# A change to a kernel

A Trainium2 kernel in raw Bass. Each change is traced through the code before it is run; then its result is given, and at the end why.

## The inputs

From the reference program:

~~~python
D_MODEL = 1024
BATCH = 1
SEQ = 512
DEPTH = 2
GRID_W = 64
CTX_LEN = 256
N_BRANCH = 3
MIX_W = 512
HEAD_DIM = 64
N_HEADS = MIX_W // HEAD_DIM
CONV_WIDTH = 3
D_DECAY_LORA = 64
D_AAA_LORA = 64
D_GATE_LORA = 128
NA_ROWS = 8
NA_COLS = 16
D_FF = -(-(8 * D_MODEL) // (3 * 256)) * 256
ROPE_THETA = 10000.0
EPS = 1e-6
LN_X_EPS = 64e-5
NEG_INF = -1e30
C_CONV = 3 * MIX_W
C_RWKV = 3 * MIX_W + D_DECAY_LORA + D_AAA_LORA
C_ATTN = 3 * MIX_W
C_GATE = N_BRANCH * D_MODEL
D_IN = C_CONV + C_RWKV + D_GATE_LORA + C_ATTN + C_GATE
IN_SPLITS = [C_CONV, C_CONV + C_RWKV, C_CONV + C_RWKV + D_GATE_LORA, C_CONV + C_RWKV + D_GATE_LORA + C_ATTN]
RWKV_SPLITS = [MIX_W, 2 * MIX_W, 3 * MIX_W, 3 * MIX_W + D_DECAY_LORA]
kernel_name = 'hybrid_conv_rwkv7_natten_dit'
_drawn_inputs = setup_inputs
def setup_inputs(seed: int = 0) -> dict:
    key = jax.random.key(seed)
    ks = jax.random.split(key, 26)
    f32 = jnp.float32
    def nrm(k, shape, s):
        return s * jax.random.normal(k, shape, f32)
    return {
        'x': nrm(ks[0], (BATCH, SEQ, D_MODEL), 1.0),
        'c': nrm(ks[1], (BATCH, D_MODEL), 1.0),
        'ctx': nrm(ks[2], (BATCH, CTX_LEN, D_MODEL), 1.0),
        'c_ctx': nrm(ks[3], (D_MODEL,), 1.0),
        'w_ada': nrm(ks[4], (DEPTH, D_MODEL, 6 * D_MODEL), D_MODEL ** -0.5),
        'b_ada': nrm(ks[5], (DEPTH, 6 * D_MODEL), 0.01),
        'norm_g': 1.0 + nrm(ks[6], (DEPTH, 4, D_MODEL), 0.05),
        'w_in': nrm(ks[7], (DEPTH, D_MODEL, D_IN), D_MODEL ** -0.5),
        'conv_w': nrm(ks[8], (DEPTH, CONV_WIDTH, MIX_W), CONV_WIDTH ** -0.5),
        'rwkv_mu': jax.random.uniform(ks[9], (DEPTH, 2, C_RWKV), f32, 0.0, 1.0),
        'rwkv_w0': jax.random.uniform(ks[10], (DEPTH, 2, MIX_W), f32, -6.0, 0.0),
        'rwkv_w2': nrm(ks[11], (DEPTH, 2, D_DECAY_LORA, MIX_W), 0.1 * D_DECAY_LORA ** -0.5),
        'rwkv_a0': nrm(ks[12], (DEPTH, 2, MIX_W), 0.1),
        'rwkv_a2': nrm(ks[13], (DEPTH, 2, D_AAA_LORA, MIX_W), 0.5 * D_AAA_LORA ** -0.5),
        'rwkv_kk': 0.85 + nrm(ks[14], (DEPTH, MIX_W), 0.05),
        'rwkv_ka': 1.0 + nrm(ks[15], (DEPTH, MIX_W), 0.05),
        'rwkv_rk': nrm(ks[16], (DEPTH, N_HEADS, HEAD_DIM), 0.1),
        'rwkv_g2': nrm(ks[17], (DEPTH, D_GATE_LORA, MIX_W), D_GATE_LORA ** -0.5),
        'lnx_g': 1.0 + nrm(ks[18], (DEPTH, MIX_W), 0.05),
        'lnx_b': nrm(ks[19], (DEPTH, MIX_W), 0.01),
        'na_rpb': nrm(ks[20], (DEPTH, N_HEADS, 2 * NA_ROWS - 1, 2 * NA_COLS - 1), 0.1),
        'w_up': nrm(ks[21], (DEPTH, N_BRANCH, MIX_W, D_MODEL), MIX_W ** -0.5),
        'w_o': nrm(ks[22], (DEPTH, D_MODEL, D_MODEL), D_MODEL ** -0.5),
        'w_ffn_in': nrm(ks[23], (DEPTH, D_MODEL, 2 * D_FF), D_MODEL ** -0.5),
        'w_ffn_out': nrm(ks[24], (DEPTH, D_FF, D_MODEL), D_FF ** -0.5),
    }
def setup_inputs(seed=0):
    import zlib
    import numpy as np
    out = dict(_drawn_inputs(seed))
    spreads = {}
    factors = {'rwkv_w2': 8.0, 'rwkv_a0': 5.367, 'lnx_g': 6.225, 'lnx_b': 46.086, 'na_rpb': 24.054}
    for name, (base, spread) in spreads.items():
        noise = np.random.default_rng([zlib.crc32(name.encode()), seed]).standard_normal(out[name].shape)
        drawn = base * np.exp(spread * noise) if base else spread * noise
        out[name] = __import__('jax').numpy.asarray(drawn.astype(out[name].dtype))
    for name, factor in factors.items():
        out[name] = (out[name] * factor).astype(out[name].dtype)
    return out
~~~

## The kernel

This version passes the check below. Parts that the changes do not touch are left out, as marked.

~~~python
import math
from contextlib import ExitStack
import numpy as np
import concourse.bass as bass
from concourse import mybir
D, SEQ, CTX, DEPTH, MIX, HD, FF = 1024, 512, 256, 2, 512, 64, 2816
P = 128
T = CTX + SEQ
GW, GR = 64, SEQ // 64
NROW, NCOL = 8, 16
KD, KM, NJ = D // P, MIX // P, FF // P
HP = MIX // P
CHUNK = 64
NBLK = T // P
# ... lines 15 to 67 left out
class Count:
    def __init__(self, sem, passes=1, per=1, primed=0):
        self.sem, self.passes, self.per, self.primed = sem, passes, per, primed
        self.total = primed + passes * per
    def ready(self, use, i, k=1):
        return i * self.per + (use * self.total + self.primed + k)
    def free(self, use, i, k=1):
        return i * self.per + (use * self.total + k)
def program(nc, a, debug=None):
# ... lines 77 to 82 left out
    with ctx:
        def sb(name, n):
            return ctx.enter_context(nc.sbuf_tensor(name, [P, n], F))
        def sem(name):
            return ctx.enter_context(nc.semaphore(name))
        side_dram, gates_dram, ddx_dram = a["side_dram"], a["gates_dram"], a["ddx_dram"]
        glob = sb("glob", 4 * P)
        IDENT, MEAN_D, SAME, PERM = [glob[:, j * P:(j + 1) * P] for j in range(4)]
# ... lines 91 to 106 left out
        with nc.sbuf_tensor("arena", [P, NA_], F) as arena:
# ... lines 108 to 110 left out
        win_hi = ctx.enter_context(nc.sbuf_tensor("branch_weights_high", [P, 3 * 8 * P], R))
# ... lines 112 to 116 left out
        banks = ctx.enter_context(nc.psum_tensor("banks", [P, 8 * 512], F))
        bank = [banks[:, i * 512:(i + 1) * 512] for i in range(8)]
# ... lines 119 to 123 left out
        class Carve:
            def __init__(self, at):
                self.at = at
            def __call__(self, n):
                self.at += n
                assert self.at <= NA_, self.at
                return arena[:, self.at - n:self.at]
        BR = arena[:, 0:3 * HP * T].rearrange("p (n k t) -> p n k t", n=3, k=HP)
# ... lines 132 to 186 left out
        before, sofar = {}, [0] * 4
# ... lines 188 to 313 left out
        def opening_pe(pe):
# ... lines 315 to 320 left out
            def columns(i):
# ... lines 322 to 324 left out
                ada_columns(ROWS0, 4, bank[1 + 2 * (i % 2)]).then_inc(ada_cols.sem, 1)
# ... lines 326 to 334 left out
        def opening_dve(dve):
            for i in range(4):
                dve.wait_ge(ada_prod.sem, ada_prod.ready(0, i))
                nc.vector.tensor_copy(ROWS0, bank[2 * (i % 2)][:, :]).then_inc(ada_moved.sem, 1)
                dve.wait_ge(ada_cols.sem, ada_cols.ready(0, i))
                add_bias(0, i * 4, 4, bank[1 + 2 * (i % 2)][:, 0:8]).then_inc(ada_copy.sem, 1)
# ... lines 341 to 355 left out
        def scales(dve, l, which):
            for n in which:
                part, is_scale = [(1, True), (2, False), (4, True), (5, False)][n]
                g = vec[:, V_NG + n * KD:V_NG + (n + 1) * KD].unsqueeze(2).to_broadcast([P, KD, 2])
                nc.vector.scalar_tensor_tensor(out=DER[l][:, n], in0=MOD[l][:, part * KD:(part + 1) * KD, :], scalar=1.0 if is_scale else 0.0,
                                               in1=g, op0=ALU.add, op1=ALU.mult)
# ... lines 362 to 370 left out
        def rms_act(act, use, segs):
# ... lines 372 to 376 left out
            nc.scalar.activation(NRS[:, lo:T], NRS[:, lo:T], ACT.Exp, scale=-0.5).then_inc(rs_made, 1)
# ... lines 378 to 392 left out
        def evict_and_square(act, l, half, use, k, ps, dst, segs, reuse):
            for s in segs:
                gain = ders[l][:, (half * 2 + 1) * KD * 2 + k * 2 + s:(half * 2 + 1) * KD * 2 + k * 2 + s + 1]
                nc.scalar.activation(dst[:, SEGS[s][0]:SEGS[s][1]], ps[s], ACT.Copy, scale=gain)
# ... lines 397 to 404 left out
        def of_norm(half):
            return (MIX_HI, MIX_LO) if half == 0 else (HX_HI, HX_LO)
        def affine(use, half, k, s):
            i = half * 2 * KD * 2 + k * 2 + s
            j = half * 3 * KD * 2 + k * 2 + s
            return ders[use // 2][:, i:i + 1], mods[use // 2][:, j:j + 1]
        def rest_dve(dve, use, half, k, lo):
# ... lines 412 to 415 left out
            high, rest = of_norm(half)
            nc.vector.tensor_tensor(rest[:, k, lo:T], WHOLE[half][k % 4][:, lo:T], high[:, k, lo:T], ALU.subtract).then_inc(norm_rest.sem, 1)
        def norm_dve(dve, use, half, segs):
            lo = SEGS[segs[0]][0]
            dve.wait_ge(rs_made, 2 * use + 1)
            for k in range(KD):
# ... lines 422 to 424 left out
                nc.vector.tensor_tensor(NTMP[half][k % 2][:, lo:T], RES[:, k, lo:T], NRS[:, lo:T], ALU.mult).then_inc(ap_scaled.sem, 1)
                if k % 2 == 0:
                    dve.drain()
                    for s in segs:
                        gain, shift = affine(use, half, k, s)
                        last = nc.vector.tensor_scalar(of_norm(half)[0][:, k, SEGS[s][0]:SEGS[s][1]], NTMP[half][k % 2][:, SEGS[s][0]:SEGS[s][1]], gain, shift, ALU.mult, ALU.add)
                    last.then_inc(norm_high["dve"].sem, 1)
                    dve.drain()
                if k:
                    rest_dve(dve, use, half, k - 1, lo)
            rest_dve(dve, use, half, KD - 1, lo)
            dve.drain()
        def norm_act(act, use, half, segs):
            for k in range(KD):
# ... lines 439 to 441 left out
                for s in segs:
                    gain, shift = affine(use, half, k, s)
                    last = nc.scalar.activation(WHOLE[half][k % 4][:, SEGS[s][0]:SEGS[s][1]], NTMP[half][k % 2][:, SEGS[s][0]:SEGS[s][1]], ACT.Identity, bias=shift, scale=gain)
                last.then_inc(norm_whole.sem, 1)
                if k % 2:
                    for s in segs:
                        gain, shift = affine(use, half, k, s)
                        last = nc.scalar.activation(of_norm(half)[0][:, k, SEGS[s][0]:SEGS[s][1]], NTMP[half][k % 2][:, SEGS[s][0]:SEGS[s][1]], ACT.Identity, bias=shift, scale=gain)
# ... lines 450 to 455 left out
        def add_dve(dve, use, half, segs, Y):
            lo = SEGS[segs[0]][0]
            dve.wait_ge(rs_made, 2 * use + 2)
            if half == 0:
                dve.wait_ge(resid_back, 16 * (use // 2 + 1))
            for k in range(KD + 1):
                if k < KD:
                    nc.vector.tensor_tensor(NTMP[half][k % 2][:, lo:T], Y[:, k, lo:T], NRS[:, lo:T], ALU.mult)
                if k:
                    nc.vector.tensor_tensor(RES[:, k - 1, lo:T], RES[:, k - 1, lo:T], NTMP[half][(k - 1) % 2][:, lo:T], ALU.add).then_inc(added.sem, 1)
                dve.drain()
        ZSEG = [(1, 1 + CTX), (2 + CTX, 2 + T)]
        def conv_step(dve, l, i, j):
# ... lines 469 to 473 left out
            for s in segs_of(l):
                (c0, c1), (z0, z1) = SEGS[s], ZSEG[s]
                w = [vec[:, bass.ds(i + (V_CW + k * HP), 1)] for k in range(3)]
                if j == 0:
                    nc.vector.tensor_tensor(ZP[:, z0:z1], tile(1, s), tile(2, s), ALU.mult)
                elif j == 1:
                    nc.vector.tensor_scalar(CA[:, c0:c1], ZP[:, z0:z1], w[1], None, ALU.mult)
                elif j < 4:
                    off, wk = ((-1, w[0]), (1, w[2]))[j - 2]
                    nc.vector.scalar_tensor_tensor(out=CA[:, c0:c1], in0=ZP[:, z0 + off:z1 + off], scalar=wk, in1=CA[:, c0:c1], op0=ALU.mult, op1=ALU.add)
                else:
                    last = nc.vector.tensor_tensor(BR[:, 0, bass.ds(i, 1), c0:c1].rearrange("p a t -> p (a t)"), tile(0, s), CA[:, c0:c1], ALU.mult)
            if j == 4:
                last.then_inc(conv_used.sem, 1)
        rw = Carve(2 * HP * T)
        RC = rw(22 * CHUNK + T)
        FIRST = RC[:, 0:4 * CHUNK].rearrange("p (h x t) -> p h x t", h=2, x=2)
        GMASK = RC[:, 4 * CHUNK:12 * CHUNK].rearrange("p (h x t) -> p h x t", h=2, x=4)
        KEEP_LEVEL = [RC[:, (12 + 2 * m) * CHUNK:(14 + 2 * m) * CHUNK] for m in range(5)]
        KEEP = RC[:, 22 * CHUNK:22 * CHUNK + T]
        RI = rw(5 * 2 * CHUNK).rearrange("p (b d t) -> p b d t", b=5, d=2)
# ... lines 495 to 503 left out
        TSEG = [(0, CTX), (CTX + 1, W1)]
# ... lines 505 to 511 left out
        STG = rw(2 * 10 * CHUNK).rearrange("p (j o t) -> p j o t", j=2, o=10)
        row_ws = Carve(NA_ - 9 * P)
        BROW = row_ws(P)
        ROWS = [slots[3][:, :], row_ws(8 * P)]
        NORM_AT = rw.at
        W_A, U_K, U_R, U_N, U_BK = 0, 1, (2, 3), 4, (5, 6)
        X1, TM, X0 = 0, 1, 2
        UA = [rw(2 * 7 * 2 * CHUNK) for _ in range(2)]
        UU = [[x[:, j * 14 * CHUNK:(j + 1) * 14 * CHUNK].rearrange("p (x h t) -> p x h t", x=7, h=2) for j in range(2)] for x in UA]
# ... lines 521 to 526 left out
        XS = [rw(2 * 6 * CHUNK) for _ in range(2)]
        XX = [x.rearrange("p (j h x t) -> p j h x t", j=2, h=2, x=3) for x in XS]
        GM = [[x[:, j * 6 * CHUNK:j * 6 * CHUNK + 4 * CHUNK].rearrange("p (d x t) -> p d x t", d=2, x=2) for j in range(2)] for x in XS]
        norm_ws = Carve(NORM_AT)
        NTMP.insert(0, [norm_ws(T) for _ in range(2)])
        WHOLE.insert(0, [norm_ws(T) for _ in range(4)])
        assert norm_ws.at <= rw.at <= NA_ - 9 * P
        def bonus(hq):
            return BR[:, 1, bass.ds(hq, 1), :].rearrange("p a t -> p (a t)")
# ... lines 536 to 561 left out
        def tile_out(l, g, s):
            return bank[6 + tile_bank(l, g, s)][:, 0:SEGS[s][1] - SEGS[s][0]]
# ... lines 564 to 588 left out
        PERIOD, LAG, NB = 15, 8, HP * NBLK
# ... lines 590 to 593 left out
        VISITS[TAIL] = start_of(NB - 1) + LIVE - LEAD - (HP - 1) * VISITS[BODY]
        FREE, AFTER = {PRO: 70, BODY: 0, TAIL: 0}, {PRO: 0, BODY: 0, TAIL: 14}
        LAST_OF_HEAD = start_of(NBLK - 1) + LIVE - 1 - LEAD
        class Chain:
            def __init__(self, block):
                self.block, self.live, self.visits, self.k = block, [], 0, 0
            def visit(self):
                if self.k < NB and start_of(self.k) == self.visits:
# ... lines 602 to 635 left out
        state_pe = Count(sem("chunk_states_multiplied"), HP * NBLK, 2)
# ... lines 637 to 670 left out
        def group_columns():
            return nc.tensor.matmul(bank[6][:, CTX:CTX + 2 * GROUP], BROW, pick[:, :], start=True, stop=True)
        def rows_pe(pe, c, banks_of):
# ... lines 674 to 677 left out
            ada_rows(ROWS[c % 2], bank[6][:, 0:P], c % GROUP).then_inc(rows_used[c % 2], 1)
            banks_of.busy[0] = (ada_taken, c + 1)
        def group_bias(q):
            add_bias(*group_place(q), GROUP, bank[6][:, CTX:CTX + 2 * GROUP])
        def rows_dve(dve, c):
            dve.wait_ge(rows_used[c % 2], c // 2 + 1)
            if c % GROUP == 0:
                if c:
                    group_bias(c // GROUP - 1)
                nc.vector.tensor_copy(BROW, bank[6][:, 0:P]).then_inc(ada_taken, 1)
            else:
                dve.drain()
                nc.vector.tensor_tensor(BROW, BROW, bank[6][:, 0:P], ALU.add).then_inc(ada_taken, 1)
# ... lines 691 to 703 left out
        def tile_rest(pool, l, g):
            pool.wait_ge(w_high.sem, w_high.ready(l, g))
            for half in (slice(0, 4 * P), slice(4 * P, 8 * P)):
                last = nc.gpsimd.tensor_tensor(slots_r[g % 3][:, half], slots[g % 3][:, half], weights_high(g)[:, half], ALU.subtract)
# ... lines 708 to 763 left out
        def lora_dve(dve, l):
            for z in [ZL] + ZR:
                nc.vector.memset(z, 0.0)
            nc.vector.memset(wide.rearrange("p (i t) -> p i t", t=W1)[:, :, CTX:CTX + 1], 0.0)
            for d in range(2):
                nc.vector.tensor_tensor(RI[:, 4, d], IDENT[:, 0:CHUNK], IDENT[:, CHUNK:P], ALU.add)
            dve.drain().then_inc(lora_mix, 1)
            dve.wait_ge(lora_copy, l + 1)
            for d in range(2):
# ... lines 773 to 777 left out
                for s in range(2):
                    (z0, z1), (c0, c1) = ZSEG[s], SEGS[s]
                    last = nc.vector.scalar_tensor_tensor(out=LD[:, d, c0:c1], in0=LD[:, d, c0:c1], scalar=vec[:, V_MUL + d:V_MUL + d + 1], in1=ZL[:, z0:z1],
                                                          op0=ALU.mult, op1=ALU.add)
                last.then_inc(lora_mix, 1)
            nc.vector.tensor_scalar(OMKA, vec[:, V_KA:V_KA + HP], -1.0, 1.0, ALU.mult, ALU.add)
# ... lines 784 to 789 left out
        def stage_pe(pe, l, st, hp, hq, chain):
# ... lines 791 to 815 left out
            def decay_and_rate(d):
# ... lines 817 to 820 left out
                for i, s in enumerate((1, 0)):
                    for x in range(2):
                        r, b = slice(64 * x, 64 * x + 64), 1 - x
                        at_bank.free(b)
                        nc.tensor.matmul(bank[6 + b][:, 0:SEGS[s][1] - SEGS[s][0]], SMALL[r, d * P:(d + 1) * P], LD[r, d, SEGS[s][0]:SEGS[s][1]],
# ... lines 826 to 937 left out
        def stage_act(act, l, st, hp, hq, chain):
# ... lines 939 to 965 left out
            def preparation():
                for d in range(2):
# ... lines 968 to 970 left out
                    for i, s in enumerate((1, 0)):
                        yield at(("both", s, d))
                        for x, dst, bias in ((0, TMP[3], V_W0), (1, TMP[5], V_A0)):
# ... lines 974 to 978 left out
                            nc.scalar.activation(dst[:, TSEG[s][0]:TSEG[s][1]], bank[7 - x][:, 0:SEGS[s][1] - SEGS[s][0]], ACT.Sigmoid,
# ... lines 980 to 985 left out
                    nc.scalar.activation(E3, E3, ACT.Exp, scale=-DECAY)
                    nc.scalar.activation(E2, TMP[4], ACT.Exp, scale=DECAY)
                    act.drain()
                    nc.scalar.activation(TMP[4], TMP[4], ACT.Exp, scale=-DECAY).then_inc(pre_act.sem, 1)
                    act.drain()
                    for (c0, c1), (k0, k1) in zip(TSEG, ((0, 4), (4, 12))):
                        last_tok = TMP[4][:, c0:c1].rearrange("p (c t) -> p c t", t=CHUNK)[:, :, CHUNK - 1 if d == 0 else 0]
# ... lines 993 to 998 left out
                    nc.scalar.activation(TMP[6], TMP[6], ACT.Exp, scale=-0.5).then_inc(pre_act.sem, 1)
            def readout():
# ... lines 1001 to 1010 left out
                for s in outs:
                    act.wait_ge(post_pe.sem, post_pe.ready(l, hp, 6 - s))
                    nc.scalar.activation(TMP[3][:, SEGS[s][0]:SEGS[s][1]], pair(6)[s], ACT.Ln, scale=1.0 / HD, bias=one[:, 1:2]).then_inc(post_act.sem, both_done)
                act.drain()
                nc.scalar.activation(TMP[3][:, lo:T], TMP[3][:, lo:T], ACT.Exp, scale=-0.5).then_inc(post_act.sem, 1)
# ... lines 1016 to 1027 left out
        def stage_dve(dve, l, st, hp, hq, chain):
# ... lines 1029 to 1037 left out
            def preparation():
# ... lines 1039 to 1054 left out
                def mixed(o, d, out):
                    c = tlo if o == 0 else 0
                    return nc.vector.scalar_tensor_tensor(out=out[:, c:], in0=out[:, c:], scalar=mu(d, o), in1=ZR[HEAD_TILE[o]][:, 1 + c:1 + W1], op0=ALU.mult, op1=ALU.add)
                for d in range(2):
# ... lines 1059 to 1071 left out
                    nc.vector.tensor_scalar(TMP[7], TMP[1], vec[:, bass.ds(hq + V_KK, 1)], None, ALU.mult).then_inc(pre_dve.sem, 1)
# ... lines 1073 to 1090 left out
                    for (t0, t1), (c0, c1) in zip(TSEG, SEGS):
                        sl = slice(None) if d == 0 else slice(None, None, -1)
                        nc.vector.tensor_tensor_scan(TMP[4][:, t0:t1][:, sl], KEEP[:, c0:c1], TMP[3][:, t0:t1][:, sl], 0.0, ALU.mult, ALU.add)
# ... lines 1094 to 1105 left out
                    assert g < at(("norm", d)), (st, hp, d, g, at(("norm", d)))
# ... lines 1107 to 1124 left out
                    nc.vector.tensor_scalar(TMP[3], TMP[5], vec[:, bass.ds(hq + V_KA, 1)], omka[:, bass.ds(hq, 1)], ALU.mult, ALU.add)
# ... lines 1126 to 1128 left out
                    nc.vector.tensor_tensor(TMP[1], TMP[1], TMP[3], ALU.mult).then_inc(pre_dve.sem, 1)
# ... lines 1130 to 1132 left out
                    nc.vector.tensor_tensor(TMP[7], TMP[7], TMP[6], ALU.mult)
# ... lines 1134 to 1144 left out
                    nc.vector.scalar_tensor_tensor(out=TMP[6][:, tlo:], in0=TMP[0][:, tlo:], scalar=vec[:, bass.ds(hq + V_RK, 1)], in1=TMP[1][:, tlo:], op0=ALU.mult, op1=ALU.mult)\
# ... lines 1146 to 1150 left out
                    nc.vector.tensor_tensor(TMP[1], TMP[1], E2, ALU.mult).then_inc(made.sem, 1)
                    assert g < at(("bonus", d)), (st, hp, d, g, at(("bonus", d)))
                    g = at(("bonus", d))
                    yield g
                    for i, s in enumerate([s for s in sum_order(l, st, d == 0) if s in outs]):
# ... lines 1156 to 1158 left out
                        nc.vector.tensor_tensor(dst, pair(6)[s], TMP[2][:, t0:t1], ALU.mult).then_inc(pre_dve.sem, both_done)
                    g += pace
                    yield g
                    nc.vector.tensor_tensor(TMP[0][:, tlo:], TMP[0][:, tlo:], TMP[4][:, tlo:], ALU.mult).then_inc(made.sem, 1)
                    g += pace
                    yield g
                    nc.vector.scalar_tensor_tensor(out=E3, in0=TMP[7], scalar=-1.0, in1=E3, op0=ALU.mult, op1=ALU.mult).then_inc(made.sem, 1)
                    g += pace
                    yield g
                    nc.vector.tensor_tensor(TMP[5], TMP[7], TMP[5], ALU.mult)
# ... lines 1169 to 1171 left out
                    nc.vector.tensor_tensor(TMP[5], TMP[5], E2, ALU.mult).then_inc(made.sem, 1)
# ... lines 1173 to 1175 left out
            def readout():
# ... lines 1177 to 1183 left out
                for s in outs:
                    c0, c1 = SEGS[s]
                    dve.wait_ge(post_pe.sem, post_pe.ready(l, hp, 4 - s))
                    nc.vector.scalar_tensor_tensor(out=TMP[1][:, c0:c1], in0=pair(6)[s], scalar=-1.0 / HD, in1=TMP[0][:, c0:c1], op0=ALU.mult, op1=ALU.add)\
# ... lines 1188 to 1191 left out
                nc.vector.tensor_tensor(TMP[1][:, lo:T], TMP[1][:, lo:T], TMP[3][:, lo:T], ALU.mult)
                dve.drain()
                yield g + 0.5
                nc.vector.tensor_scalar(TMP[1][:, lo:T], TMP[1][:, lo:T], vec[:, bass.ds(hp + V_LG, 1)], vec[:, bass.ds(hp + V_LB, 1)], ALU.mult, ALU.add)
# ... lines 1196 to 1200 left out
                nc.vector.tensor_tensor(bonus(hp)[:, lo:T], TMP[1][:, lo:T], TMP[4][:, lo:T], ALU.mult).then_inc(post_dve.sem, 1)
# ... lines 1202 to 1214 left out
        def stage_sp(sp, l, st, hp, hq):
# ... lines 1216 to 1221 left out
            def store(o, d):
# ... lines 1223 to 1225 left out
                for s, (n0, n1) in enumerate(((0, 2), (2, NBLK))):
                    dst = ddx_dram[bass.ds(hq * (2 * NBLK) + 2 * n0, 2 * (n1 - n0)), :, place, :].rearrange("c p t -> p c t")
                    x = src[:, TSEG[s][0]:TSEG[s][1]].rearrange("p (c t) -> p c t", t=CHUNK)
# ... lines 1229 to 1311 left out
        def lanes(d):
            return slice(d * CHUNK, (d + 1) * CHUNK)
# ... lines 1314 to 1323 left out
        def edge_at(s, j, h, x):
            return bank[HOME[s][h]][:, j * 2 * CHUNK + x * CHUNK:j * 2 * CHUNK + (x + 1) * CHUNK]
        def update_at(s, j, h):
            return bank[HOME[s][h]][:, 4 * CHUNK + j * CHUNK:4 * CHUNK + (j + 1) * CHUNK]
        def gram_banks(s, j):
            A, B, C, D = HOME[s]
            return (A, B) if j else (C, D)
        def state_at(s, j):
            return bank[HOME[s][0]][:, j * 4 * CHUNK:(j + 1) * 4 * CHUNK]
        def block_pe(pe, l, k):
            s, i, n = k % 2, k // 2, k % NBLK
            outputs = outputs_of(l, n)
            A, B, C, D = [bank[b] for b in HOME[s]]
# ... lines 1337 to 1356 left out
            for j in range(2):
# ... lines 1358 to 1360 left out
                out = [bank[b].rearrange("p (x t) -> p x t", t=CHUNK) for b in gram_banks(s, j)]
# ... lines 1362 to 1405 left out
            if k + 1 < NB:
# ... lines 1407 to 1416 left out
            for j in range(2):
                for d in range(2):
                    for h in range(2):
                        rows = lanes(d)
                        out = (C, D)[d][HALF[h], j * 2 * CHUNK:(j + 1) * 2 * CHUNK]
                        last = nc.tensor.matmul(out if outputs else out[:, CHUNK:], zz[j][rows, h],
# ... lines 1423 to 1425 left out
            for j in range(2):
                on_act(5 + j)
                out = state_at(s, j)
                for d in range(2):
                    if outputs:
                        for h in range(2):
                            nc.tensor.matmul(out[HALF[h], d * CHUNK:(d + 1) * CHUNK], qv[j][:, d, h], uu[j][:, U_R[d], h], start=(d == 0 and j == 0), stop=False, skip_group_check=True)
# ... lines 1433 to 1435 left out
            for j in range(2):
                out = state_at(s, j)
                if n or j:
# ... lines 1439 to 1446 left out
                    for d in range(2) if outputs else ():
                        for h in range(2):
                            last = nc.tensor.matmul(out[HALF[h], d * CHUNK:(d + 1) * CHUNK], ST[HALF[h], d], gm[j][HALF[h], d, 0], start=False, stop=True, skip_group_check=True)
                last.then_inc(state_pe.sem, 1)
                if j == 0:
                    yield True
        def block_act(act, l, k):
            s, i, n, hp = k % 2, k // 2, k % NBLK, k // NBLK
            outputs = outputs_of(l, n)
            A, B, C, D = [bank[b] for b in HOME[s]]
# ... lines 1457 to 1483 left out
            for j in range(2):
# ... lines 1485 to 1487 left out
                act.wait_ge(state_pe.sem, state_pe.ready(l, k, 1 + j))
                for d in range(2):
                    last = nc.scalar.activation(ST[:, d], out[:, (2 + d) * HD:(3 + d) * HD], ACT.Identity, scale=DC[:, bass.ds(hp * (4 * NBLK) + (d * 2 * NBLK + chunk_of(d, n, j)), 1)])
                last.then_inc(state_act.sem, 1 if outputs else 2)
                for d in range(2) if outputs else ():
                    c = chunk_of(d, n, j)
                    last = nc.scalar.activation(YD[:, d, c * CHUNK:(c + 1) * CHUNK], out[:, d * CHUNK:(d + 1) * CHUNK], ACT.Copy)
# ... lines 1495 to 1499 left out
        def block_dve(dve, l, k):
            s, i, n = k % 2, k // 2, k % NBLK
            A, B, C, D = HOME[s]
# ... lines 1503 to 1506 left out
            for j in range(2):
# ... lines 1508 to 1510 left out
                nc.vector.tensor_tensor(uu[j][:, 1:5].rearrange("p x h t -> p h x t"), two[:, :, 2 * CHUNK:6 * CHUNK].rearrange("p h (x t) -> p h x t", x=4),
                                        GMASK, ALU.mult).then_inc(blk_dve[s].sem, 1)
                ends = xx[:, j, :, X1:X0 + 1:X0]
                nc.vector.tensor_tensor(ends, two[:, :, 0:2 * CHUNK].rearrange("p h (x t) -> p h x t", x=2), FIRST, ALU.mult)
                dve.drain()
                nc.vector.tensor_tensor(ends, ends, RI[:, 4, 0].unsqueeze(1).unsqueeze(1).to_broadcast([P, 2, 2, CHUNK]), ALU.add).then_inc(blk_dve[s].sem, 1)
                yield True
            for m in range(1, 6):
                on_pe(2 * m + 5)
                x = X1 if m > 1 else TM
                edges = BANKS[:, A:B + 1, 0:4 * CHUNK].rearrange("p h (j c) -> p j h c", j=2)[:, :, :, x * CHUNK:2 * CHUNK]
                mask = KEEP_LEVEL[m - 1][:, x * CHUNK:2 * CHUNK].unsqueeze(1).unsqueeze(1).to_broadcast([P, 2, 2, (2 - x) * CHUNK])
                kept = xx[:, :, :, x:TM + 1].rearrange("p j h x t -> p j h (x t)")
                nc.vector.tensor_tensor(kept, edges, mask, ALU.mult).then_inc(blk_dve[s].sem, 1)
# ... lines 1525 to 1527 left out
                nc.vector.tensor_tensor(inverse, inverse, BANKS[:, A:B + 1, 4 * CHUNK:6 * CHUNK].rearrange("p h (j t) -> p j h t", j=2), ALU.add).then_inc(blk_dve[s].sem, 1)
# ... lines 1529 to 1535 left out
            for j in range(2):
                x0, r = 0 if outputs_of(l, n) else 1, 2 * s + j
                nc.vector.tensor_tensor(gm[j][:, :, x0:2], BANKS[:, C:D + 1, j * 2 * CHUNK:(j + 1) * 2 * CHUNK].rearrange("p d (x t) -> p d x t", x=2)[:, :, x0:2],
# ... lines 1539 to 1568 left out
        def rwkv_pool(pool, l):
            tail = FIRST_TILE[TAIL, HP - 1]
            for g in range(2, NRW + 2):
                if g == tail + 3:
                    pool.wait_ge(made.sem, made.ready(l, HP - 1, 10))
                    for y in range(NT):
                        kind, i = tile_kind(y)
                        if kind == "side" and 3 <= i < 6:
# ... lines 1577 to 1582 stand in the diff
                    pool.wait_ge(at_tables, 16 * (l + 1))
                    bias_masks(pool, l, 0)
                tile_rest(pool, l, g)
        at = Carve(WS0)
        AC = at(2 * SEQ + 3 * 256)
        COS, SIN = AC[:, 0:SEQ], AC[:, SEQ:2 * SEQ]
        NEG = [AC[:, 2 * SEQ + j * 256:2 * SEQ + (j + 1) * 256] for j in range(3)]
        CT = at(3 * T).rearrange("p (j t) -> p j t", j=3)
        CA = CT[:, 1, :]
        KR = at(SEQ)
        QC = at(CTX)
        SM = [at(8) for _ in range(2)]
        assert at.at <= ZR_AT
        at = Carve(ZR_AT)
        QKV = [at(3 * T).rearrange("p (j t) -> p j t", j=3) for _ in range(2)]
        SX = [at(512) for _ in range(3)]
        assert at.at <= WIDE_AT + 5 * W1
        at = Carve(WIDE_AT + 5 * W1)
        BIAS = at(2 * GR * BX).rearrange("p (e r x) -> p e r x", e=2, r=GR)
        BN = at(2 * 3 * 256).rearrange("p (e v c r) -> p e v c r", e=2, v=3, c=KCOLS)
        QZ = at(2 * SEQ).rearrange("p (o q) -> p o q", o=2)
        VA = at(9 * P).rearrange("p (j c) -> p j c", j=9)
        RT = [at(SEQ), at(SEQ)]
        PX = [at(512) for _ in range(2)]
# ... lines 1607 to 1612 stand in the diff
        SPILL_ATT_AT = NA_ - 9 * P - 2 * T
        assert SPILL_AT + 3 * T <= SPILL_ATT_AT and at.at <= SPILL_ATT_AT
        at = Carve(SPILL_ATT_AT)
        SPILL_ATT = [at(T) for _ in range(2)]
        SIDE = side_dram.rearrange("(h j) p t -> h p j t", h=HP)
        qkv_loaded = Count(sem("qkv_loaded"), HP, 16)
        conv_loaded = Count(sem("conv_inputs_loaded"), HP, 16)
        conv_used = Count(sem("conv_inputs_used"), HP)
        at_tables = sem("attention_tables_loaded")
        bias_load = sem("bias_loaded")
# ... lines 1623 to 1629 stand in the diff
            return [(g, True) for g in range(4)] + [(g, False) for g in range(2) if l == 0]
        NU = [6, 4]
        u_score = [Count(sem(f"scores_{l}"), HP, NU[l]) for l in range(2)]
        u_prob = [Count(sem(f"probabilities_{l}"), HP, NU[l]) for l in range(2)]
        u_tr = [Count(sem(f"transposed_{l}"), HP, NU[l]) for l in range(2)]
# ... lines 1635 to 1649 left out
        def q_of(j0, hp, s=1):
            return QKV[hp % 2][:, j0, SEGS[s][0]:SEGS[s][1]]
# ... lines 1652 to 1654 left out
        def attn_pe(pe, l):
# ... lines 1656 to 1675 left out
                where[0] = point(hp, i)
                spent[0] += opening[hp][i] if i < 3 else per_unit * (0.4 if i % 2 else 0.6)
                filler.upto(spent[0])
            for hp in range(HP):
                fill(hp, 0)
                if hp == 0:
# ... lines 1682 to 1689 stand in the diff
                    last = nc.tensor.transpose(bank[2 + j // 4][:, (j % 4) * P:(j % 4 + 1) * P], src, IDENT)
                last.then_inc(a_swap.sem, 1)
                fill(hp, 1)
                pe.wait_ge(a_rot.sem, a_rot.ready(l, hp, 2))
                def scores(p):
                    g, lat = ps[p]
                    sc = [bank[2 * (p % 2) + e] for e in range(2)]
                    if lat:
# ... lines 1698 to 1700 left out
                        for e, r in enumerate(HEADS):
                            last = nc.tensor.matmul(sc[e][:, 256:512], QZ[r, 1, g * P:(g + 1) * P], q_of(1, hp, 0)[r], start=True, stop=True)
                    else:
                        for e, r in enumerate(HEADS):
                            last = nc.tensor.matmul(sc[e][:, 256:512], QC[r, g * P:(g + 1) * P], q_of(1, hp, 0)[r], start=True, stop=True)
                    last.then_inc(u_score[l].sem, 1)
                def weighted(p):
# ... lines 1708 to 1712 left out
                    for kt in kts:
                        for e, r in enumerate(HEADS):
                            v = VA[:, 5 + kt, r] if kt >= 2 else VA[:, VCOL0.index(k0 + 16 * kt), r]
                            last = nc.tensor.matmul(bank[4 + p % 2][r, 0:P], v, PT[:, e, kt * P:(kt + 1) * P], start=(kt == kts[0]), stop=(kt == 3))
# ... lines 1717 to 1721 left out
                for p, (g, lat) in enumerate(ps):
                    pe.wait_ge(u_prob[l].sem, u_prob[l].ready(0, hp, p + 1))
                    for e in range(2):
                        for kt in (range(4) if lat else range(2, 4)):
                            last = nc.tensor.transpose(bank[2 * (p % 2) + e][:, kt * P:(kt + 1) * P], PX[e][:, kt * P:(kt + 1) * P], IDENT)
# ... lines 1727 to 1743 left out
        def attn_act(act, l):
# ... lines 1745 to 1776 left out
            for hp in range(HP):
                act.wait_ge(qkv_loaded.sem, qkv_loaded.ready(l, hp, 16))
                nc.scalar.activation(VS[:, 0:CTX], q_of(2, hp, 0), ACT.Copy)
                nc.scalar.activation(col_major(VS[:, CTX:T]), tokens(q_of(2, hp)), ACT.Copy)
                nc.scalar.activation(col_major(QZ[:, 1, :], True), tokens(q_of(0, hp)), ACT.Copy, scale=SCALE)
                if l == 0:
# ... lines 1783 to 1789 stand in the diff
                last.then_inc(a_values.sem, 1)
                between(hp, 1)
                ps = pairs(l)
                def probabilities(p):
                    g, lat = ps[p]
                    act.wait_ge(u_max[l].sem, u_max[l].ready(0, hp, p + 1))
                    lo = 0 if lat else 256
                    for e in range(2):
                        if p + e >= 2:
                            act.wait_ge(u_prob[l].sem, u_prob[l].ready(0, hp, p + e - 1))
                        last = nc.scalar.activation(SX[(2 * p + e) % 3][:, lo:512], bank[2 * (p % 2) + e][:, lo:512], ACT.Exp,
# ... lines 1801 to 1818 left out
        def attn_dve(dve, l):
            dve.wait_ge(at_tables, 16 * (l + 1))
            dve.sem_inc(a_biased.sem, 1)
            row_thread = Thread(rows_steps(dve, l))
            for hp in range(HP):
                dve.wait_ge(qkv_loaded.sem, qkv_loaded.ready(l, hp, 16))
# ... lines 1825 to 1832 stand in the diff
                    else:
                        nc.vector.tensor_tensor(col_major(KR), tokens(RT[0]), tokens(RT[1]), ALU.add)
                    dve.drain().then_inc(a_rot.sem, 1)
                dve.wait_ge(a_bias.sem, a_bias.ready(l, hp))
                ps = pairs(l)
                def maxima(p):
# ... lines 1839 to 1845 left out
                def conv(j):
# ... lines 1847 to 1849 left out
                    if j == 4:
                        g = NRW + (1 if hp == 0 else 2)
                        assert gap_of[l, ATT, 0, (g, min(tile_segs(l, g)))] <= point(hp, 8), (hp, gap_of[l, ATT, 0, (g, min(tile_segs(l, g)))])
# ... lines 1853 to 1855 left out
                def normalized(p):
# ... lines 1857 to 1863 left out
                    for e in range(2):
                        last = nc.vector.tensor_scalar(PX[e][:, lo:512], SX[(2 * p + e) % 3][:, lo:512], SM[p % 2][:, 4 + e:5 + e], None, ALU.mult)
# ... lines 1866 to 1888 left out
        def copy_out(dve, l, hp, ps, p):
            g, lat = ps[p]
            dve.wait_ge(u_out[l].sem, u_out[l].ready(0, hp, p + 1))
            ob = bank[4 + p % 2][:, 0:P]
            if lat:
                g0 = 3 - g
                dst = BR[:, 2, bass.ds(hp, 1), CTX:T].rearrange("p a (r c) -> p (a r) c", r=GR)[:, :, g0 * QCOLS:(g0 + 1) * QCOLS]
                src = ob[:, ::-1].rearrange("p (c r) -> p r c", r=GR)
            else:
                dst = BR[:, 2, bass.ds(hp, 1), g * P:(g + 1) * P].rearrange("p a t -> p (a t)")
                src = ob
            nc.vector.tensor_copy(dst, src).then_inc(u_oc[l].sem, 1)
        def load_bias(pool, l, hp):
            for e in range(2):
                for x in range(QCOLS):
                    off = a["rpb"][l, bass.ds(hp * (2 * RPB) + (RPB_PAD - 16 + e * RPB + x), 31 * (2 * GR - 1) + 17)]
# ... lines 1905 to 1910 stand in the diff
            per = 2 * QCOLS * 16
            pool.wait_ge(bias_load, (l * HP + hp + 1) * per)
            for e in range(2):
                for v, shift in enumerate((16, 8, 0)):
                    nc.gpsimd.tensor_tensor(BN[:, e, v], BIAS[:, e, :, shift:shift + KCOLS].rearrange("p r x -> p x r"),
# ... lines 1916 to 1920 left out
        def attn_pool(pool, l):
            load_conv(pool, 0)
            tile_rest(pool, l, NRW + 2)
            rwkv_spilled(pool, l)
            for hp in range(HP):
                if hp:
                    pool.wait_ge(a_biased.sem, a_biased.free(l, hp))
                    bias_masks(pool, l, hp)
                g0 = FIRST_TILE[ATT, hp]
# ... lines 1930 to 1935 stand in the diff
                    pool.wait_ge(conv_used.sem, conv_used.ready(l, hp))
                    load_conv(pool, hp + 1)
                    tile_rest(pool, l, g0 + 5)
        def bias_window(ap):
            rows = ap[0:31 * (2 * GR - 1) + 17]
            return bass.AP(tensor=rows.tensor, offset=rows.offset, ap=[[31, GR], [31, GR], [1, BX]])
        mg = Carve(2 * WS0)
# ... lines 1943 to 1961 left out
        def branch_round(l, n, k):
            lo = SEGS[segs_of(l)[0]][0]
            nc.scalar.activation(BR_HI[:, n, k, lo:T], BR[:, n, k, lo:T], ACT.Copy).then_inc(br_high, 1)
        def branch_rest(dve, l, n, k):
            lo = SEGS[segs_of(l)[0]][0]
            dve.wait_ge(br_high, 3 * HP * l + n * HP + k + 1)
            nc.vector.tensor_tensor(BR_LO[:, n, k, lo:T], BR[:, n, k, lo:T], BR_HI[:, n, k, lo:T], ALU.subtract).then_inc(br_low, 1)
# ... lines 1969 to 1997 left out
        def load_gates(sp, l, i, b):
            sp.wait_ge(m_used.sem, m_used.free(l, i, 3 * b + 3))
            lo = 0 if l == 0 else CTX
            sp.dma_start(GATE[b][:, :, lo:T], gates_dram.rearrange("(n k) p t -> p n k t", n=3)[:, :, bass.ds(i * 2 + b, 1), lo:T]
                         .rearrange("p n a t -> p n (a t)")).then_inc(m_load[b].sem, 16)
        def merge_act(act, l):
            lo = 0 if l == 0 else CTX
# ... lines 2005 to 2051 left out
        def merge_dve(dve, l):
            lo = 0 if l == 0 else CTX
# ... lines 2054 to 2062 left out
            with dve.Fori(0, KD // 2) as i:
                for u in range(NM):
# ... lines 2065 to 2069 left out
                    for s in segs_of(l):
                        c0, c1 = SEGS[s]
                        last = nc.vector.tensor_tensor(dst[s] if n == 0 else MT[:, c0:c1], pair(2 * (u % 4))[s], GATE[b][:, n, c0:c1], ALU.mult)
# ... lines 2073 to 2149 left out
        ff = Carve(0)
# ... lines 2151 to 2236 left out
        def ffn_round(act, l, i, u, to=None):
            wait_slab(act, l, "ffn_in", u, i)
            return nc.scalar.activation(W_HI[u % 2] if to is None else to, slots[u][:, :], ACT.Copy).then_inc(f_high.sem, 1)
# ... lines 2240 to 2304 left out
        def ffn_dve(dve, l):
            lo = SEGS[segs_of(l)[0]][0]
            def gated(i):
                for t in range(2):
                    dve.wait_ge(f_silu.sem, f_silu.ready(l, i, t + 1))
                    dve.wait_ge(f_prod.sem, f_prod.ready(l, i, 2 * t + 2))
                    for s in segs_of(l):
                        c0, c1 = SEGS[s]
                        last = nc.vector.tensor_tensor(MID[:, bass.ds(i * 2 + t, 1), c0:c1].rearrange("p a t -> p (a t)"), pair(4 * t + 2)[s], SL[t][:, c0:c1], ALU.mult)
# ... lines 2314 to 2349 left out
        def _(sp):
            sync_program(sp)
            for k in range(KD):
                sp.wait_ge(added.sem, added.ready(2 * DEPTH - 1, k))
                sp.dma_start(a["out"][:, k * SEQ:(k + 1) * SEQ], RES[:, k, CTX:T]).then_inc(s_out, 16)
# ... lines 2355 to 2415 left out
def arrays():
    return {
        "glob": (P, 4 * P), "rwkv_tables": (P, 22 * CHUNK + T), "attn_tables": (P, 2 * SEQ + 768),
# ... lines 2419 to 2423 left out
def layout(x, c, ctx, c_ctx, w_ada, b_ada, norm_g, w_in, conv_w, rwkv_mu, rwkv_w0, rwkv_w2, rwkv_a0, rwkv_a2,
# ... lines 2425 to 2482 left out
    for k, shape in arrays().items():
        assert out[k].shape == shape, (k, out[k].shape, shape)
        out[k] = np.ascontiguousarray(out[k])
    return out
def build(nc):
# ... lines 2488 to 2491 left out
    a["side_dram"] = nc.dram_tensor("side_projections", [6 * HP, P, T], F, kind="Internal").ap()
    a["gates_dram"] = nc.dram_tensor("gate_projections", [3 * KD, P, T], F, kind="Internal").ap()
    a["ddx_dram"] = nc.dram_tensor("chunk_inputs", [HP * 2 * NBLK, P, 10, CHUNK], F, kind="Internal").ap()
    a["resid_dram"] = nc.dram_tensor("residual_kept", [P, KD * T], F, kind="Internal").ap()
    a["out"] = nc.dram_tensor("out", [P, KD * SEQ], F, kind="ExternalOutput").ap()
    return a
def kernel(**inputs):
# ... lines 2499 to 2504 left out
    y = got.results[0]["out"].reshape(P, KD, SEQ)
    return np.ascontiguousarray(y.transpose(2, 1, 0).reshape(1, SEQ, D))
~~~

## The check

Each version is built for the chip and then run in the instruction-level simulator with its race detector on. The run must end, and the outputs must be finite and agree with the reference within bounds. A version can fail by a data race, a semaphore race, a deadlock, NaN or inf, wrong values, a read of memory that it has not written, or a refusal by the build. The simulator fills memory that was never written with NaN and refuses most reads of bytes that still belong to an earlier tile.

## Change 1, to the kernel above

~~~diff
--- before.py
+++ after.py
@@ -1577,6 +1577,7 @@
                             done = spilled[spill_no(y) % 3]
                             pool.wait_ge(done.sem, done.ready(l, spill_no(y) // 3, 16))
                     load_qkv(pool, 0)
+                    load_turned(pool, 0)
                     pool.dma_start(AC, a["attn_tables"]).then_inc(at_tables, 16)
                 if g == tail + 4:
                     pool.wait_ge(post_dve.sem, post_dve.ready(l, HP - 2, 4))
@@ -1607,6 +1608,9 @@
         VS = arena[:, at.at - 1024:at.at - 1024 + T]
         PT = at(2 * 512).rearrange("p (e c) -> p e c", e=2)
         WIN_ATT = [w_parts[:, b * 8 * P:(b + 1) * 8 * P] for b in range(2)]
+        TURNED = [BR[:, 0, 2:4].rearrange("p k t -> p (k t)")[:, 0:2 * SEQ], at(2 * SEQ)]
+        def turned(hp):
+            return TURNED[min(hp, 1)].rearrange("p (j t) -> p j t", j=2)
         assert at.at <= NJ * T + 2 * KD * T
         at = Carve(NJ * T + 2 * KD * T + 2 * 8 * P)
         ZP = at(T + 3)
@@ -1623,7 +1627,8 @@
         a_bias = Count(sem("bias_masked"), HP, 1)
         a_biased = Count(sem("bias_used"), HP, 1, primed=1)
         a_stage = Count(sem("attention_staged"), HP, 1)
-        a_swap = Count(sem("attention_swapped"), HP, 3)
+        a_swap = Count(sem("attention_values_transposed"), HP)
+        turned_loaded = Count(sem("turned_queries_and_keys_loaded"), HP, 16 * 8)
         a_rot = Count(sem("attention_rotated"), HP, 2)
         a_values = Count(sem("attention_values_copied"), HP, 1)
         def pairs(l):
@@ -1682,8 +1687,6 @@
                     phase_wait(pe, "pe")
                 pe.wait_ge(qkv_loaded.sem, qkv_loaded.ready(l, hp, 16))
                 pe.wait_ge(a_biased.sem, a_biased.free(l, hp))
-                for j in range(2):
-                    nc.tensor.matmul(bank[j][:, :], PERM, q_of(j, hp), start=True, stop=True).then_inc(a_swap.sem, 1)
                 pe.wait_ge(a_stage.sem, a_stage.ready(l, hp))
                 for j in range(9):
                     src = VS[:, (j - 7) * P:(j - 6) * P] if j >= 7 else VS[:, CTX + VCOL0[j] * GR:CTX + VCOL0[j] * GR + P]
@@ -1783,7 +1786,7 @@
                     nc.scalar.activation(QC, q_of(0, hp, 0), ACT.Copy, scale=SCALE)
                 act.drain().then_inc(a_stage.sem, 1)
                 between(hp, 0)
-                act.wait_ge(a_swap.sem, a_swap.ready(l, hp, 3))
+                act.wait_ge(a_swap.sem, a_swap.ready(l, hp))
                 for j in range(3):
                     n = min(4, 9 - 4 * j)
                     last = nc.scalar.activation(VA[:, 4 * j:4 * j + n, :].rearrange("p j c -> p (j c)"), bank[2 + j][:, 0:n * P], ACT.Copy)
@@ -1825,8 +1828,9 @@
                 for j in range(2):
                     scale = SCALE if j == 0 else 1.0
                     nc.vector.scalar_tensor_tensor(out=RT[0], in0=q_of(j, hp), scalar=scale, in1=COS, op0=ALU.mult, op1=ALU.mult)
-                    dve.wait_ge(a_swap.sem, a_swap.ready(l, hp, j + 1))
-                    nc.vector.scalar_tensor_tensor(out=RT[1], in0=bank[j][:, :], scalar=scale, in1=SIN, op0=ALU.mult, op1=ALU.mult)
+                    if j == 0:
+                        dve.wait_ge(turned_loaded.sem, turned_loaded.ready(l, hp, 16 * 8))
+                    nc.vector.scalar_tensor_tensor(out=RT[1], in0=turned(hp)[:, j], scalar=scale, in1=SIN, op0=ALU.mult, op1=ALU.mult)
                     dve.drain()
                     if j == 0:
                         nc.vector.tensor_tensor(col_major(QZ[:, 0, :], True), tokens(RT[0]), tokens(RT[1]), ALU.add)
@@ -1905,6 +1909,11 @@
                     pool.dma_start(BIAS[x * GR:(x + 1) * GR, e], bias_window(off)).then_inc(bias_load, 16)
         def load_qkv(pool, hp):
             pool.dma_start(QKV[hp % 2], SIDE[hp, :, 3:6]).then_inc(qkv_loaded.sem, 16)
+        def load_turned(pool, hp):
+            for g in range(4):
+                for half in range(2):
+                    to, of = 32 * g + 16 * half, 32 * g + 16 * (1 - half)
+                    pool.dma_start(turned(hp)[to:to + 16], SIDE[hp, of:of + 16, 3:5, CTX:T]).then_inc(turned_loaded.sem, 16)
         def load_conv(pool, hp):
             pool.dma_start(CT, SIDE[hp, :, 0:3]).then_inc(conv_loaded.sem, 16)
         def bias_masks(pool, l, hp):
@@ -1930,6 +1939,9 @@
                 if hp + 1 < HP:
                     pool.wait_ge(qkv_loaded.sem, qkv_loaded.ready(l, hp, 16))
                     load_qkv(pool, hp + 1)
+                    if hp:
+                        pool.wait_ge(a_rot.sem, a_rot.ready(l, hp, 2))
+                    load_turned(pool, hp + 1)
                 for g in range(g0 + (2 if hp else 3), min(g0 + 5, NT)):
                     tile_rest(pool, l, g)
                 if hp + 1 < HP:
~~~

### Trace

**Step 1, the hunks.**
- `rwkv_pool`: adds `load_turned(pool, 0)` after `load_qkv(pool, 0)` at `g == tail + 3`.
- Layout: adds `TURNED[0]` (first 1024 columns of `BR[:, 0, 2:4]`), `TURNED[1]` (`at(2 * SEQ)` after `PT`), and `turned(hp)`.
- Counters: `a_swap` goes from 3 per head pair to 1; `turned_loaded` has 16 * 8 = 128 per head pair.
- `attn_pe`: removes two matmuls with `PERM` into banks 0 and 1 and their increments.
- `attn_act`: waits for `a_swap.ready(l, hp)`.
- `attn_dve`: reads `turned(hp)[:, j]` instead of `bank[j]`, after a wait on `turned_loaded`.
- `load_turned`: eight DMAs of 16 partitions each from the GpSimd queue.
- `attn_pool`: `load_turned(pool, hp + 1)`, with an `a_rot` wait only when `hp` is nonzero.

**Step 2, shapes and the swap.** `SIDE[hp, of:of + 16, 3:5, CTX:T]` has shape 16 x 2 x 512. `turned(hp)[to:to + 16]` has the same shape: `TURNED[0]` flattens 2 * 768 = 1536 columns and keeps 1024. For g = 0 the partitions are 0..15 from 16..31 and 16..31 from 0..15; for g = 3 they are 96..111 from 112..127 and the reverse. All 128 partitions are written and both planes are covered. Whether this equals `PERM`, signs included, depends on the left-out table construction; nothing printed contradicts it. The DMA goes from DRAM to SBUF with partitions in dim 0 on both sides of the SBUF operand, and DVE now has two SBUF inputs plus an immediate, both starting at partition 0. Legal.

**Step 3, `a_swap`.** Per head pair only `last.then_inc(a_swap.sem, 1)` after the nine transposes remains. With HP = 4, layer 0 hp 0 waits for 1, hp 3 for 4, and layer 1 hp 0 for 5. The increments match. Banks 2 to 4 are the ones ACT reads, and it still waits after the last transpose.

**Step 4, waits lost with the matmuls.** DVE formerly waited on PE before writing `RT[1]`, `QZ[:, 0]` and `KR`. Could PE still read the old `QZ` or `KR`? At hp ≥ 1 DVE has gone through the previous pair's maxima, which follow `u_score` increments attached to the score matmuls, so those reads are finished. At hp = 0 the last rwkv readout on DVE follows the `post_pe` and `post_act` counts of the last head pair. `RT[0]` was already written before the removed wait. The exact aliases of `QZ` and `KR` with rwkv storage are left out. Banks 0 and 1 are now first written by the scores, after `a_rot` and `a_biased.free`.

**Step 5, lifetime of `TURNED[0]`.** It is written at `tail + 3` and read by DVE at hp = 0. The later writer of those bytes is `conv_step` with `BR[:, 0, i]` for i = 2 and 3, on DVE after those reads. `bonus` uses plane 1 and `rw` starts at `2 * HP * T`, plane 2. No printed rwkv buffer is in plane 0.

**Step 6, lifetime of `TURNED[1]`.** For hp 2 and 3 the rewrite is gated by `a_rot.ready(l, hp, 2)`, for hp = 1 and 2. Those increments come from `dve.drain().then_inc(a_rot.sem, 1)`, after both reads of `turned(hp)`. This closes for them. For the load of hp = 1, the region may overlap rwkv block storage; `WIDE_AT` and the body of `rwkv_spilled` are left out, so neither the overlap nor the total against 38 * 768 = 29184 columns can be formed.

**Step 7, does the new Pool wait deadlock?** At hp = 1 Pool waits for DVE's rotation of hp = 1. That needs `turned_loaded` for hp = 1, issued one iteration earlier, and `qkv_loaded` likewise. Tiles: hp 0 rests up to g0 + 4, then g0 + 5. The four-per-pair pattern leaves two tiles of the next pair already rested, so PE can finish the prior pair. No cycle shows.

**Step 8, values of `turned_loaded`.** Layer 0: hp 0 waits for 128, hp 1 for 256, hp 3 for 512; layer 1 hp 0 for 640. The totals are right. Are the increments of one batch ordered against the next batch's?
- hp 2's batch is issued after `a_rot` of hp 1, and DVE reached that only past its wait for 256. Ordered.
- hp 3's batch is ordered the same way after the wait for 384.
- Layer 1's hp 0 batch comes after much work of layer 1 that follows DVE's wait for 512. Ordered.
- hp 1's batch: Pool runs `pool.wait_ge(qkv_loaded.sem, qkv_loaded.ready(l, hp, 16))`, `load_qkv(pool, hp + 1)`, then skips `if hp:` and issues `load_turned(pool, 1)`.

**Step 9, following the last case.** Does any Pool wait between the two batches imply that hp 0's eight DMAs have finished? The `qkv_loaded` wait covers `load_qkv(pool, 0)`, a different DMA issued before them. The `at_tables` wait covers a DMA issued after them. The Trainium skill's page "DMA: Bandwidth & Descriptors" says that DMAs on one queue are not ordered in completion; the `qkv_loaded` wait, for a DMA issued before the eight, does not prove that they have landed. `bias_masks` waits for `bias_load`; `tile_rest` waits for `w_high`; neither printed wait names `turned_loaded` or `a_rot`. The body of `rwkv_spilled` is unseen, though its name concerns spills.

If no other wait proves it, up to 256 counts can be in flight from 16 DMAs while DVE waits for 128. In that case, say seven DMAs of hp 0 have finished (112) and one of hp 1 adds 16: the wait for 128 would pass with 16 partitions of `turned(0)` stale. The same page warns of this for DMAs in flight that share a semaphore, since each of 16 engines adds its own 1. The older `load_qkv` has a completion wait before the next load, which orders its increments; the new counter has no wait of its own there for hp = 0.

**Step 10, does DVE's wait perhaps precede the second batch anyway?** DVE reaches it after the rwkv phase, and Pool's path to hp 0's loads has no printed dependence on `a_rot`. It is unordered in both directions.

**Step 11, weighing.** The likeliest fault is the wait for 128, which increments of either the hp 0 or hp 1 batch could meet if no wait orders the two batches. Real timing would probably have hp 0's batch landed early, so wrong values are unlikely; a race detector judging by order would then report the semaphore. An overlap race on `TURNED[1]` or a full arena is possible but rests on unseen lines. The forecast is a semaphore race, first met in layer 0 at hp = 0.

Verdict before the run: it fails with a semaphore race (chance of passing: 23 in 100).

### Result

The version failed with a data race.

~~~text
RaceCondition: Single-core race (core 0)
WRITE(arena) without proper synchronization with prior op READ(branch_weights_high) which is PE instruction #6798, but this WRITE is only synchronized with PE instructions through #6796. The current op is SDMA packets on SWDGE queue 0 (qPoolDynamic) engines 0,1,2,3,4,5,6,7,8,9,10,11,12,13,14,15 (#7 on engine 0).
Prior Instruction I-7765 :  PE Matmult out=[dt.float32@banks_set+3072:[[4096, 128], [1, 256]]] in=[dt.float32r@resid_rounded_set:[[6144, 128], [1, 256]], dt.float32r@branch_weights_high_set+2048:[[3072, 128], [1, 128]]] start_tensor_calc=False stop_tensor_calc=False tile_size=(128, 128) tile_position=(0, 0) 
Current Instruction I-32573 :  PL DMACopy out=[dt.float32@arena_set+1536:[[35200, 16], [512, 2], [1, 512]]] in=[dt.float32@side_projections_set+307456:[[768, 16], [98304, 2], [1, 512]]] queue=qPoolDynamic mode=Copy oob_is_err=True cce_op=AluOpType.bypass single_packet=False ant_dge_precooked=False  update:S[turned_queries_and_keys_loaded]+=16
~~~

## Trying a fix

The message sets the hp 0 DMA into `arena` column 1536 (`TURNED[0]`, columns 1536 to 2559) against PE #6798 reading `branch_weights_high` at 2048. `win_hi` is allocated after the `with` of `arena` closes, so its 3 * 8 * 128 = 3072 columns likely lie on `BR` plane 0, also 4 * 768 = 3072. Projection tiles still use those weights at `tail + 3`; the `TURNED` line put the buffer there. The repair needs other bytes and a load after their last rwkv use. `PT` has 1024 columns, is first written after the scores that wait for `a_rot`, and costs no space. `post_dve` of the last head pair orders its load. Step 9's shared counter also needs a wait between the hp 0 and hp 1 batches.

~~~diff
--- before.py
+++ after.py
@@ -1578,5 +1578,4 @@
                             pool.wait_ge(done.sem, done.ready(l, spill_no(y) // 3, 16))
                     load_qkv(pool, 0)
-                    load_turned(pool, 0)
                     pool.dma_start(AC, a["attn_tables"]).then_inc(at_tables, 16)
                 if g == tail + 4:
@@ -1609,5 +1608,5 @@
         PT = at(2 * 512).rearrange("p (e c) -> p e c", e=2)
         WIN_ATT = [w_parts[:, b * 8 * P:(b + 1) * 8 * P] for b in range(2)]
-        TURNED = [BR[:, 0, 2:4].rearrange("p k t -> p (k t)")[:, 0:2 * SEQ], at(2 * SEQ)]
+        TURNED = [PT.rearrange("p e c -> p (e c)"), at(2 * SEQ)]
         def turned(hp):
             return TURNED[min(hp, 1)].rearrange("p (j t) -> p j t", j=2)
@@ -1932,4 +1931,6 @@
             tile_rest(pool, l, NRW + 2)
             rwkv_spilled(pool, l)
+            pool.wait_ge(post_dve.sem, post_dve.ready(l, HP - 1, 4))
+            load_turned(pool, 0)
             for hp in range(HP):
                 if hp:
@@ -1942,4 +1943,6 @@
                     if hp:
                         pool.wait_ge(a_rot.sem, a_rot.ready(l, hp, 2))
+                    else:
+                        pool.wait_ge(turned_loaded.sem, turned_loaded.ready(l, hp, 16 * 8))
                     load_turned(pool, hp + 1)
                 for g in range(g0 + (2 if hp else 3), min(g0 + 5, NT)):
~~~

No turned load touches plane 0 any more. The `post_dve` wait puts the first load, and with it the hp 1 load, after the last readout and the PE and ACT work that it waits for. The wait for 128 orders the two batches on one counter. Remaining risks are a left-out user of `PT` or `TURNED[1]`, a readout count other than four, or a left-out tile dependence that turns the new Pool wait into a deadlock. A pass is somewhat likelier than not. Chance of passing: 66 in 100.

The patched version passed the check.

The run confirms that moving the hp 0 buffer and load ends the race; no version was run on a chip. The fault is cured. Given up is the load's overlap with the last rwkv work. The first write of `PT`, and what the last `post_dve` count implies for PE and ACT, rest on left-out lines, though the text before the patch states them as fact. The hp 0 wait for 128 was not tested alone, so its need is unproven.

## Why change 1 failed

Different names do not make different bytes: a tensor allocated after an arena's `with` has closed may reuse the arena's columns, and a write there must be ordered against that tensor's reads and writes. The message shows that the hp 0 load and `branch_weights_high` share bytes: PE #6798 reads them, and the load is ordered only after PE #6796. Before the change, the printed writer of plane 0 through `BR` was `conv_step`. Its last step carries a build-time `gap_of` assertion on the place of a projection tile, which orders nothing at run time; the wait that would do so is not printed.

A chip would be exposed too: the Trainium skill's architecture page calls unsynchronised concurrent access to the same memory a real hazard. Weights could be overwritten before use.

The trace in hindsight. Step 5 went wrong: "No printed rwkv buffer is in plane 0." It looked only at carves of `arena` and at `bonus`, and took a tensor with its own name to have its own bytes. The added load also sits just before `tile_rest(pool, l, g)`, which itself reads `weights_high(g)`, so such tiles were visibly still live.

Step 7's "four-per-pair pattern" and "two tiles" fit the printed bounds, if each tile is rested once. Pair 0 ends with `tile_rest(pool, l, g0 + 5)` and pair 1 begins at its own `g0 + 2`, so its `g0` is four higher and two of its tiles are already rested.

The semaphore race of steps 8 to 10 was not what the message reports. No run showed it. In the patched version, at hp 0 Pool waits for `turned_loaded.ready(l, hp, 16 * 8)` before the next batch, so increments of that batch come after those which DVE's wait for 128 counts.

To carry over. When a change gives a new buffer a place inside a large arena, check every tensor allocated after that arena's `with` has closed, and order the new buffer's writes and reads against the reads and writes of each one that overlaps it.
